# A change to a kernel

A Trainium2 kernel in Tile. Each change is traced through the code before it is run; then its result is given, and at the end why.

## The inputs

From the reference program:

~~~python
D_MODEL = 1024
BATCH = 1
SEQ = 512
DEPTH = 2
EXPAND = 2
D_INNER = EXPAND * D_MODEL
CHUNK = 128
NORM_EPS = 1e-6
S5_WIDTH = D_INNER // 2
S5_GROUP = 16
S5_GROUPS = S5_WIDTH // S5_GROUP
S5_STATE = 64
SSD_WIDTH = D_INNER - S5_WIDTH
SSD_HEAD_DIM = 64
SSD_HEADS = SSD_WIDTH // SSD_HEAD_DIM
SSD_GROUPS = 2
SSD_REP = SSD_HEADS // SSD_GROUPS
SSD_STATE = 128
SSD_CONV = 4
SSD_CONV_DIM = SSD_WIDTH + 2 * SSD_GROUPS * SSD_STATE
AB_PROJ = D_INNER + S5_WIDTH + SSD_CONV_DIM + SSD_HEADS
RET_HEADS = 4
RET_QK_DIM = D_MODEL // RET_HEADS
RET_V_DIM = D_INNER // RET_HEADS
RET_PROJ = 2 * RET_HEADS * RET_QK_DIM + 2 * D_INNER
ROPE_BASE = 10000.0
N_EVEN = (DEPTH + 1) // 2
N_ODD = DEPTH // 2
kernel_name = 's5_ssd_retention_hybrid'
F32 = jnp.float32
_first_inputs = setup_inputs
_narrow_inputs = setup_inputs
~~~

The reference program's inputs, by name, type and shape:

~~~text
x: float32 [1, 512, 1024]
layer_norm_w: float32 [2, 1024]
ab_w_in: float32 [1, 1024, 4624]
s5_lam_re: float32 [1, 64, 64]
s5_lam_im: float32 [1, 64, 64]
s5_log_dt: float32 [1, 64]
s5_b_re: float32 [1, 64, 64, 16]
s5_b_im: float32 [1, 64, 64, 16]
s5_c_re: float32 [1, 64, 16, 64]
s5_c_im: float32 [1, 64, 16, 64]
s5_d: float32 [1, 1024]
s5_glu_w: float32 [1, 1024, 1024]
s5_glu_b: float32 [1, 1024]
ssd_conv_w: float32 [1, 4, 1536]
ssd_conv_b: float32 [1, 1536]
ssd_dt_bias: float32 [1, 16]
ssd_a_log: float32 [1, 16]
ssd_d: float32 [1, 16]
ssd_norm_w: float32 [1, 1024]
ab_w_out: float32 [1, 2048, 1024]
ret_w_in: float32 [1, 1024, 6144]
ret_gn_w: float32 [1, 2048]
ret_gn_b: float32 [1, 2048]
ret_w_out: float32 [1, 2048, 1024]
final_norm_w: float32 [1024]
~~~

## The kernel

This version passes the check below. Parts that the changes do not touch are left out, as marked.

~~~python
import math
from contextlib import ExitStack, contextmanager
import numpy as np
import concourse.bass as bass
import concourse.tile as tile
from concourse import mybir
from concourse.masks import make_identity
from concourse._compat import with_exitstack
F32 = mybir.dt.float32
F32R = mybir.dt.float32r
I32 = mybir.dt.int32
AF = mybir.ActivationFunctionType
ALU = mybir.AluOpType
P = 128
SEQ = 512
D = 1024
KD = D // P
EPS = 1e-6
NC4 = SEQ // P
T5 = 8
NK = SEQ // T5
# ... lines 22 to 36 stand in the diff
LN2_LO = -2.12194440e-4
TWO_PI_1 = 6.28125
TWO_PI_2 = 0.0019350051879882812
TWO_PI_3 = 2.0 * math.pi - 6.28125 - 0.0019350051879882812
@with_exitstack
def trunk_kernel(ctx: ExitStack, tc: tile.TileContext, a: dict, out: bass.AP):
    nc = tc.nc
    vec, act, pool, pe, sp = nc.vector, nc.scalar, nc.gpsimd, nc.tensor, nc.sync
    cp = ctx.enter_context(tc.tile_pool(name="cp", bufs=1))
    wq = ctx.enter_context(tc.tile_pool(name="wq", bufs=2))
    hp = ctx.enter_context(tc.tile_pool(name="hp", bufs=1))
    wp = ctx.enter_context(tc.tile_pool(name="wp", bufs=2))
    tp = ctx.enter_context(tc.tile_pool(name="tp", bufs=1))
    sv = ctx.enter_context(tc.tile_pool(name="sv", bufs=1))
    sm = ctx.enter_context(tc.tile_pool(name="sm", bufs=1))
    pp = ctx.enter_context(tc.tile_pool(name="pp", bufs=4, space=bass.MemoryType.PSUM))
    dp = ctx.enter_context(tc.tile_pool(name="dp", bufs=1, space=bass.MemoryType.DRAM))
    def acc(name):
        return pp.tile([P, 512], F32, name=name, tag="acc", bufs=3)
    def aux(name, tag="a"):
        return pp.tile([P, 512], F32, name=name, tag=tag, bufs=2 if tag == "a" else 3)
    def const(name, shape, src=None):
        t = cp.tile(shape, F32, name=name)
        if src is not None:
            sp.dma_start(t, src)
        return t
    wcount = [0]
    wdma = {}
    def after(name):
        return tc.issue_after(wdma[name])
    @contextmanager
    def rank(v):
        old = tc.cur_priority
        tc.cur_priority = v
        yield
        tc.cur_priority = old
    def rank_w():
        wcount[0] += 1
        return rank(-2000000 + 20 * wcount[0])
    def rank_e():
        return rank(-1000000 + 20 * wcount[0])
    def ld_w(src, name, halves=1, ahead=0):
        raw = wp.tile([P, KD, P], F32, name=name + "w", tag="raw", bufs=3)
        with rank(tc.cur_priority - ahead):
# ... lines 81 to 88 stand in the diff
                act.activation(h[:, k:k + n], raw[:, k:k + n], AF.Copy)
                vec.tensor_tensor(lo[:, k:k + n], raw[:, k:k + n], h[:, k:k + n].bitcast(F32), op=ALU.subtract)
        return h, lo
    def mm3(ps, w, xh, xl, ks=range(KD), start=True, stop=True):
        wh, wl = w
        ks = list(ks)
        for i, k in enumerate(ks):
            pe.matmul(ps, wh[:, k, :], xh[k], start=start and i == 0, stop=False)
            pe.matmul(ps, wh[:, k, :], xl[k], start=False, stop=False)
            pe.matmul(ps, wl[:, k, :], xh[k], start=False, stop=stop and i == len(ks) - 1)
    def split(src, th, tl):
        act.activation(th, src, AF.Copy)
        vec.tensor_tensor(tl, src, th.bitcast(F32), op=ALU.subtract)
    lnw = const("lnw", [P, 2, KD])
    ident = cp.tile([P, P], F32, name="ident")
    make_identity(nc, ident)
    ones = cp.tile([P, 1], F32, name="ones")
    vec.memset(ones, 1.0)
    def rsqrt_col(parts, n, name):
        r = sm.tile([P, 8], F32, name=name, tag="rs_col", bufs=2)
        st, ms, ms8, y, t, u = (r[:, i:i + 1] for i in range(6))
        vec.tensor_scalar(st, parts[0], n * EPS, None, op0=ALU.add)
        for p in parts[1:-1]:
            vec.tensor_tensor(st, st, p, op=ALU.add)
        vec.tensor_scalar(ms, st, parts[-1], 1.0 / n, op0=ALU.add, op1=ALU.mult)
        vec.tensor_scalar(y.bitcast(I32), ms.bitcast(I32), 1, None, op0=ALU.logical_shift_right)
        vec.tensor_scalar(ms8, ms, -1.0 / 8192, None, op0=ALU.mult)
        vec.tensor_scalar(y.bitcast(I32), y.bitcast(I32), -1.0, 1597463007.0, op0=ALU.mult, op1=ALU.add)
        vec.scalar_tensor_tensor(t, y, y, ms, op0=ALU.mult, op1=ALU.mult)
        vec.scalar_tensor_tensor(u, t, -3.0, y, op0=ALU.add, op1=ALU.mult)
        vec.scalar_tensor_tensor(t, u, u, ms, op0=ALU.mult, op1=ALU.mult)
        vec.scalar_tensor_tensor(y, t, -12.0, u, op0=ALU.add, op1=ALU.mult)
        vec.scalar_tensor_tensor(t, y, y, ms8, op0=ALU.mult, op1=ALU.mult)
        vec.scalar_tensor_tensor(u, t, 768.0 / 8192, y, op0=ALU.add, op1=ALU.mult)
        return u
    def rsqrt_small(y, ss, n, name, w=4):
        ms = sm.tile([P, w], F32, name=name + "ms", tag="rs_ms", bufs=2, padded_shape=[P, 4])
        vec.tensor_scalar(ms, ss, 1.0 / n, EPS, op0=ALU.mult, op1=ALU.add)
        yi = sm.tile([P, w], I32, name=name + "yi", tag="rs_yi", bufs=2, padded_shape=[P, 4])
        vec.tensor_scalar(yi, ms.bitcast(I32), 1, None, op0=ALU.logical_shift_right)
        vec.tensor_scalar(yi, yi, -1.0, 1597463007.0, op0=ALU.mult, op1=ALU.add)
        cur = yi.bitcast(F32)
        for it in range(3):
            t = sm.tile([P, w], F32, name=f"{name}t{it}", tag="rs_t", bufs=2, padded_shape=[P, 4])
# ... lines 133 to 136 left out
    def rstd(sqs, n, name, bc):
        ps = aux(name + "ps")
        for c in range(NC4):
            for i, s in enumerate(sqs):
                pe.matmul(ps[:, c:c + 1], s[:, c * P:(c + 1) * P], ones,
                          start=i == 0, stop=i == len(sqs) - 1)
        y = sm.tile([P, 4], F32, name=name + "y", tag="rs_y", bufs=4)
        rsqrt_small(y, ps[:, 0:4], n, name)
        pb = aux(name + "pb")
        for c in range(NC4):
            pe.transpose(pb[:, c * P:(c + 1) * P], y[:, c:c + 1].broadcast_to([P, P]), ident)
        act.activation(bc, pb, AF.Copy)
        return y
    def t(tag, name, dt=F32, n=SEQ):
        return (hp if tag in ("x", "m") else tp).tile([P, n], dt, name=name, tag=tag, bufs=BUFS[tag], padded_shape=[P, SEQ + 4 if tag == "p" else SEQ])
    def f(name, shape, dt=F32):
        return tp.tile(shape, dt, name=name, tag="f", bufs=BUFS["f"])
    def big(name, shape):
        return tp.tile(shape, F32, name=name, tag="big", bufs=1)
# ... lines 156 to 169 stand in the diff
            return raw
        def mm1(ps, raw, x):
            for k in range(KD):
                pe.matmul(ps, raw[:, k, :], x[k], start=k == 0, stop=k == KD - 1)
        def proj(src, name, tag="acc", ahead=0):
            ps = acc(name) if tag == "acc" else aux(name, tag)
            if name in SPLIT:
                mm3(ps, ld_w(src, name, ahead=ahead), xh, xl)
            else:
                mm1(ps, ld_raw(src, name, ahead), xn)
            return ps
        warm = aux("warm", "b")
        with rank(-4000000):
            for i in range(WARM):
                pe.matmul(warm[:, 0:P], ones.broadcast_to([P, P]), ones.broadcast_to([P, P]), start=True, stop=True)
            act.activation(sv.tile([P, 1], F32, name="warm_act"), ones, AF.Copy)
        rbc = cp.tile([P, SEQ], F32, name="rbc0")
        with rank(-3000000):
            s5pr = t("m", "s5p", n=192).rearrange("p (i w) -> p i w", w=64)
            sp.dma_start(s5pr, a["s5p"])
            sp.dma_start(lnw, a["lnw"])
            w0 = []
            for k in range(KD):
                sp.dma_start(xs[k], a["xT"][k])
                if k == 0:
                    w0 += [ld_raw(a["w_u"][m], f"u{m}") for m in range(1)]
            w0 += [ld_raw(a["w_u"][m], f"u{m}") for m in range(1, 2)]
            for k in range(KD):
                q = t("p", f"xq{k}")
                act.activation(q, xs[k], AF.Square)
                act.activation(xs[k], xs[k], AF.Identity, scale=lnw[:, 0, k:k + 1])
                if k:
                    vec.tensor_tensor(sq[0], sq[0], q, op=ALU.add)
                sq.append(q)
            pu = [acc(f"u{m}") for m in range(2)]
            for k in range(KD):
                pe.matmul(pu[0], w0[0][:, k, :], xs[k], start=k == 0, stop=k == KD - 1)
            rstd(sq[:1], D, "rs0", rbc)
# ... lines 208 to 227 stand in the diff
                if m > 1:
                    act.activation(ud, sd, AF.Copy)
                else:
# ... lines 231 to 293 stand in the diff
            g = t("v", f"cva{m}")
            with rank_e():
                act.activation(g, ps, AF.Identity, scale=cvw[:, m, 3:4], bias=cvw[:, m, 4:5])
                for j in range(2, -1, -1):
                    d = 3 - j
                    vec.scalar_tensor_tensor(g[:, d:], ps[:, 0:SEQ - d], cvw[:, m, j:j + 1], g[:, d:],
# ... lines 300 to 312 stand in the diff
                pe.matmul(ps_cb[:, gr * P:(gr + 1) * P], bT[gr][:, cs], cT[gr][:, cs], start=True, stop=True)
            cbn = t("s", f"cbn{c}").rearrange("p (i g l) -> p i g l", i=2, g=2)
            cbm, bn = cbn[:, 0], cbn[:, 1]
            vec.tensor_tensor(cbm, ps_cb[:, 0:256].rearrange("p (g l) -> p g l", g=2),
                              tri.unsqueeze(1).broadcast_to([P, 2, P]), op=ALU.mult)
            if c < NC4 - 1:
                ps_b = aux(f"pb{c}", "b")
                for gr in range(2):
                    pe.transpose(ps_b[:, gr * P:(gr + 1) * P], bT[gr][:, cs], ident)
                act.activation(bn.rearrange("p g l -> p (g l)"), ps_b[:, 0:256], AF.Copy)
            for gr in range(2):
                hs = slice(8 * gr, 8 * gr + 8)
                xdt = t("v", f"xdt{c}{gr}").rearrange("p (h d) -> p h d", d=64)
                ps_x = aux(f"px{c}{gr}", "b")
                for i in range(4):
# ... lines 328 to 357 stand in the diff
                                             ps_y[:, pr * P:(pr + 1) * P], op0=ALU.mult, op1=ALU.add)
                if c == 0:
                    prev[gr] = t("s", f"prev{gr}")
                    act.activation(prev[gr], ps_s, AF.Copy)
                elif c < NC4 - 1:
                    h_ = prev[gr].rearrange("p (h d) -> p h d", d=64)
                    vec.tensor_tensor(h_, h_, cd[:, c, hs].unsqueeze(2).broadcast_to([P, 8, 64]), op=ALU.mult)
                    vec.tensor_tensor(prev[gr], prev[gr], ps_s, op=ALU.add)
        z_d = dp.tile([16, P, SEQ], F32, name="z_d")
        def gate_in(m):
            ps = proj(a["w_za" if m >= 8 else "w_zb"][m % 8], f"z{m}", ahead=AZ)
            with rank_e():
                zt = t("p", f"z{m}s")
                act.activation(zt, ps, AF.Silu if m in SILU_Z else AF.Copy)
                sp.dma_start(z_d[m], zt)
        y5h, y5l, za = [None] * 8, [None] * 8, [None] * 8
        ybh, ybl = [None] * 8, [None] * 8
        def glu_in(m):
            if za[m - m % 2] is None:
                zp = f(f"za{m}r", [P, 2, SEQ])
                za[m - m % 2:m - m % 2 + 2] = [zp[:, 0], zp[:, 1]]
            zt = za[m]
            sp.dma_start(zt, z_d[8 + m])
# ... lines 381 to 387 stand in the diff
            if m // 2 in GELU_P:
                act.activation(y, y, AF.Gelu_apprx_tanh)
            (pool if m in POOL_Z else vec).tensor_tensor(zt, zt, y, op=ALU.mult)
            split(y, h, lo)
            y5h[m], y5l[m] = h, lo
        def ssd_norm(gr):
            yb = xbc[0:8]
            sqs = []
            for i in range(4):
                m = 4 * gr + i
                zt = t("p", f"zb{m}r")
                sp.dma_start(zt, z_d[m])
                if m not in SILU_Z:
                    act.activation(zt, zt, AF.Silu)
                pool.tensor_tensor(yb[m], yb[m], zt, op=ALU.mult)
                act.activation(zt, yb[m], AF.Square)
                if i:
                    pool.tensor_tensor(sqs[0], sqs[0], zt, op=ALU.add)
                sqs.append(zt)
            rg = t("m", f"rg{gr}")
            rstd(sqs[:1], 512, f"rsg{gr}", rg)
            for i in range(4):
                m = 4 * gr + i
                vec.scalar_tensor_tensor(yb[m], yb[m], chp[:, 1, m:m + 1], rg, op0=ALU.mult, op1=ALU.mult)
# ... lines 412 to 422 stand in the diff
            mm3(ps, ld_w(a["w_glu"][m], f"gl{m}"), y5h, y5l)
            with rank_e():
                sg = t("p", f"sg{m}")
                act.activation(sg, ps, AF.Sigmoid, bias=chp[:, 3, m:m + 1])
                vec.tensor_tensor(sg, sg, za[m], op=ALU.mult)
                h, lo = t("x", f"yah{m}", F32R), t("x", f"yal{m}", F32R)
# ... lines 429 to 449 stand in the diff
        eng.tensor_tensor(t1, xr, yr, op=ALU.mult)
        eng.tensor_tensor(t2, xi, yi, op=ALU.mult)
        eng.tensor_tensor(orr, t1, t2, op=ALU.subtract)
        eng.tensor_tensor(t1, xr, yi, op=ALU.mult)
        eng.tensor_tensor(t2, xi, yr, op=ALU.mult)
        eng.tensor_tensor(oi, t1, t2, op=ALU.add)
    def s5_params(pr):
        W = 64
        cnt = [0]
        scr = [t("m", f"s5scr{i}").rearrange("p (i w) -> p i w", w=W) for i in range(3)]
        scr2 = t("m", "s5scr3").rearrange("p (i w) -> p i w", w=2 * W)
        def s():
# ... lines 462 to 480 left out
        sf, em = exp_parts(pr[:, 2, :])
        dt = s()
        vec.tensor_tensor(dt, em, sf, op=ALU.add)
        lr = s()
        vec.tensor_scalar(lr, pr[:, 0, :], -1e-4, None, op0=ALU.min)
        li = pr[:, 1, :]
        xa = s()
        vec.tensor_tensor(xa, lr, dt, op=ALU.mult)
        sf, em = exp_parts(xa)
        mag = s()
        vec.tensor_tensor(mag, em, sf, op=ALU.add)
# ... lines 492 to 494 left out
        vec.tensor_tensor(th, li, dt, op=ALU.mult)
        n = s()
        vec.tensor_scalar(n, th, 0.5 / math.pi, MAGIC, op0=ALU.mult, op1=ALU.add)
        vec.tensor_scalar(n, n, MAGIC, None, op0=ALU.subtract)
        for cst in (TWO_PI_1, TWO_PI_2, TWO_PI_3):
            vec.scalar_tensor_tensor(th, n, -cst, th, op0=ALU.mult, op1=ALU.add)
        hh = scr2[:, 0]
        vec.tensor_scalar(hh[:, 0:W], th, 0.5, None, op0=ALU.mult)
        vec.scalar_tensor_tensor(n, hh[:, 0:W], -1.0, hh[:, 0:W], op0=ALU.mult, op1=ALU.max)
        vec.tensor_scalar(hh[:, W:], n, -1.0, 0.5 * math.pi, op0=ALU.mult, op1=ALU.add)
        zz = scr2[:, 1]
        vec.tensor_tensor(zz, hh, hh, op=ALU.mult)
# ... lines 507 to 511 left out
        vec.scalar_tensor_tensor(qq, qq, 1.0, hh, op0=ALU.add, op1=ALU.mult)
# ... lines 513 to 519 left out
        vec.tensor_tensor(nr, cm_, mag, op=ALU.mult)
        vec.tensor_tensor(nr, nr, em1, op=ALU.add)
        vec.tensor_scalar(pw[:, 0, 0, :], nr, 1.0, None, op0=ALU.add)
        den, t1, t2 = s(), s(), s()
        vec.tensor_tensor(den, lr, lr, op=ALU.mult)
        vec.tensor_tensor(t1, li, li, op=ALU.mult)
        vec.tensor_tensor(den, den, t1, op=ALU.add)
        vec.reciprocal(den, den)
# ... lines 528 to 530 left out
        vec.tensor_tensor(t1, nr, lr, op=ALU.mult)
        vec.tensor_tensor(t2, ai, li, op=ALU.mult)
        vec.tensor_tensor(t1, t1, t2, op=ALU.subtract)
        vec.tensor_tensor(cf[:, 0, :], t1, den, op=ALU.mult)
        vec.tensor_tensor(t1, ai, lr, op=ALU.mult)
        vec.tensor_tensor(t2, nr, li, op=ALU.mult)
        vec.tensor_tensor(t1, t1, t2, op=ALU.add)
# ... lines 538 to 540 left out
        for n_ in (1, 2, 4):
            base = pw[:, n_ - 1, :, :]
            sh_ = [P, n_, W]
            cmul(vec, (pw[:, n_:2 * n_, 0, :], pw[:, n_:2 * n_, 1, :]),
                 (pw[:, 0:n_, 0, :], pw[:, 0:n_, 1, :]),
                 (base[:, 0, :].unsqueeze(1).broadcast_to(sh_), base[:, 1, :].unsqueeze(1).broadcast_to(sh_)),
                 sh_, "pw", (cm1[:, 0:n_, :], cm2[:, 0:n_, :]))
        al = f("s5al", [P, 8, 2, 32])
        sb = [P, 8, 32]
        cmul(vec, (al[:, :, 0, :], al[:, :, 1, :]),
             (pw[:, :, 0, 32:64], pw[:, :, 1, 32:64]),
             (cf[:, 0, 32:64].unsqueeze(1).broadcast_to(sb), cf[:, 1, 32:64].unsqueeze(1).broadcast_to(sb)),
             sb, "al", (cm1[:, :, 0:32], cm2[:, :, 0:32]))
        pws = sv.tile([P, 2, 8, 2, 32], F32, name="s5pws")
        pool.memset(pws[:, :, 0, 0, :], 1.0)
        pool.memset(pws[:, :, 0, 1, :], 0.0)
        for par in range(2):
            q = slice(64 * par, 64 * par + 64)
            act.activation(pws[0:64, par, 1:8], pw[q, 0:7, :, 0:32], AF.Copy)
            for c in range(2):
                act.activation(pws[64:128, par, 1:8, c], pw[q, 0:7, c, 0:32], AF.Copy, scale=1.0 - 2.0 * c)
        al_d = dp.tile([8, 2, 64, 2, 32], F32, name="al_d")
        for h in range(2):
            sp.dma_start(al_d[:, :, :, h].rearrange("k c x f -> x (k c) f"),
                         al[64 * h:64 * h + 64].rearrange("p k c f -> p (k c) f"))
        m8 = sv.tile([P, 32], F32, name="s5m8")
        vec.tensor_tensor(m8, mag[:, 0:32], mag[:, 0:32], op=ALU.mult)
        for _ in range(2):
            vec.tensor_tensor(m8, m8, m8, op=ALU.mult)
        rot = big("rot", [P, 2, 32, NK])
# ... lines 571 to 588 left out
        for _ in range(3):
# ... lines 590 to 593 left out
        while n < NK:
# ... lines 595 to 597 left out
            for k0 in range(0, n, 16):
                nn = min(16, n - k0)
                sh = [P, 32, nn]
                cc, cs_ = (lv[:, i].unsqueeze(2).broadcast_to(sh) for i in range(2))
                xr, xi = (rot[:, i, :, k0:k0 + nn] for i in range(2))
# ... lines 603 to 608 left out
    def s5_setup(s5):
        kd = dp.tile([4, P, 2, 256], F32, name="kd")
        zt = f("s5z", [P, 2, P])
        pool.memset(zt, 0.0)
        for j in range(4):
            sp.dma_start(kd[j, :, :, 0:P], zt)
        cf = s5["cf"]
        sH = [P, 16, 16]
        bAh, bd = [], []
        for ci in range(2):
            x = t("m", f"s5bA{ci}").rearrange("p (g c) -> p g c", c=16)
            sp.dma_start(x, a["s5bA"][:, ci])
            bAh.append(x)
        cm = t("m", "s5cm").rearrange("p (i g c) -> p i g c", i=2, c=16)
        for gh in range(2):
            gl = slice(16 * gh, 16 * gh + 16)
            c0 = cf[:, 0, gl].unsqueeze(2).broadcast_to(sH)
            c1 = cf[:, 1, gl].unsqueeze(2).broadcast_to(sH)
            d = [t("m", f"s5bd{gh}{par}").rearrange("p (g c) -> p g c", c=32) for par in range(2)]
            for par in range(2):
                pool.memset(d[par][:, :, 16 - 16 * par:32 - 16 * par], 0.0)
            for ci in range(2):
                pool.tensor_tensor(cm[:, 0], c0, bAh[ci][:, gl], op=ALU.mult)
                pool.tensor_tensor(cm[:, 1], c1, bAh[1 - ci][:, gl], op=ALU.mult)
                for par in range(2):
                    q = slice(64 * par, 64 * par + 64)
                    pool.tensor_tensor(d[par][64 * ci:64 * ci + 64, :, 16 * par:16 * par + 16], cm[q, ci], cm[q, 1 - ci],
                                       op=ALU.subtract if ci else ALU.add)
            bd.append(d)
        y_d = dp.tile([8, P, SEQ], F32, name="y_d")
        o_d = dp.tile([4, 4, P, SEQ], F32, name="o_d")
        eye, dK = const("eye", [P, 16], a["eye"]), const("dK", [P, 8], a["dK"])
        s5.update(eye=eye, dK=dK, kd=kd, bd=bd, y_d=y_d, o_d=o_d, X={}, U={}, y={}, os={})
    def s5_state(s5, u_d, j):
        rot = s5["rot"]
        U = f(f"U{j}", [P, 16, NK])
        for tt in range(T5):
            sp.dma_start(U[16 * tt:16 * tt + 16],
                         u_d[tt, 256 * j:256 * j + 256, :].rearrange("(g c) k -> c g k", c=16))
        pss = [aux(f"S{j}{c}") for c in range(2)]
        for par in range(2):
            g0 = 16 * j + 8 * par
            al, b, tm = (f(f"{n}{j}{par}", [P, 2, 8, 2, 32]) for n in ("al", "b", "tm"))
            for tt in range(T5):
                src = s5["al_d"][T5 - 1 - tt, :, g0:g0 + 8].rearrange("c g h f -> c (g h f)")
                sp.dma_start(al[16 * tt:16 * tt + 16].rearrange("p c g h f -> p c (g h f)"),
                             src.partition_broadcast(16))
            sp.dma_start(b, a["s5bP"][j, par])
# ... lines 657 to 670 left out
        act.activation(mg, s5["m8"][:, g8].unsqueeze(2).broadcast_to([P, 8, NK]), AF.Copy)
# ... lines 672 to 688 left out
        X = (gt[0], mg)
# ... lines 690 to 693 left out
        s5["X"][j], s5["U"][j] = X, U
    def s5_kern(s5, j):
        pws, kd, bd = (s5[k] for k in ("pws", "kd", "bd"))
        sh = [P, 4, T5, 16]
        s5["os"][j] = []
        o_d = s5["o_d"]
        ct = t("m", f"ct{j}").rearrange("p (i r g c) -> p i r g c", i=2, r=2, c=16)
        sp.dma_start(ct, a["s5c"][j])
        for hf in range(2):
            gs = slice(8 * j + 4 * hf, 8 * j + 4 * hf + 4)
            os = []
            for par in range(2):
                o, tm = t("m", f"O{j}{hf}{par}"), t("m", f"ot{j}{hf}{par}")
                for c, x in enumerate((o, tm)):
                    pool.tensor_tensor(x.rearrange("p (g k c) -> p g k c", g=4, c=16),
                                       ct[:, c, par, 4 * hf:4 * hf + 4].unsqueeze(2).broadcast_to(sh),
                                       pws[:, par, :, c, gs].rearrange("p k g -> p g k").unsqueeze(3).broadcast_to(sh),
                                       op=ALU.mult)
                pool.tensor_tensor(o, o, tm, op=ALU.add)
                sp.dma_start(o_d[j, 2 * hf + par], o)
                os.append(o.rearrange("p (g l) -> p g l", g=4))
            s5["os"][j].append(os)
    def s5_taps(s5, j):
        kd, bd = s5["kd"], s5["bd"]
        ps_k = aux(f"K{j}")
        for hf, os in enumerate(s5["os"][j]):
            for i in range(4):
                gp = 8 * j + 4 * hf + i
                for par in range(2):
                    pe.matmul(ps_k[32 * i:32 * i + 32, hf * P:(hf + 1) * P], bd[gp // 16][par][:, gp % 16, :],
                              os[par][:, i], start=par == 0, stop=par == 1)
        ks = t("m", f"ks{j}", n=2 * P).rearrange("p (g l) -> p g l", g=2)
        act.activation(ks.rearrange("p g l -> p (g l)"), ps_k[:, 0:256], AF.Copy)
        for hf in range(2):
            vec.scalar_tensor_tensor(ks[:, hf, 0:16], s5["eye"], s5["dK"][:, 2 * j + hf:2 * j + hf + 1],
                                     ks[:, hf, 0:16], op0=ALU.mult, op1=ALU.add)
        sp.dma_start(kd[j, :, :, P:], ks)
    def s5_out(s5, j):
        kd, y_d, X, U = s5["kd"], s5["y_d"], s5["X"][j], s5["U"][j]
        O = []
        for qt in range(4):
            o = t("m", f"Or{j}{qt}")
            sp.dma_start(o, s5["o_d"][j, qt])
            O.append(o.rearrange("p (g l) -> p g l", g=4))
        Tp = []
        for hf in range(2):
            x = f(f"T{j}{hf}", [P, 8, P])
            for tt in range(T5):
                src = kd[j, :, hf, P - 16 * tt:2 * P - 16 * tt].rearrange("(q c) l -> c q l", c=16)
                sp.dma_start(x[16 * tt:16 * tt + 16], src)
            Tp.append(x)
        ysb = [t("m", f"ysb{j}{th}").rearrange("p (t i c) -> p t i c", t=4, c=16) for th in range(2)]
        for hf in range(2):
            ps_y = aux(f"Y{j}{hf}")
            for i in range(4):
                for par in range(2):
                    q = slice(64 * par, 64 * par + 64)
                    dst = ps_y[q, i * P:(i + 1) * P]
# ... lines 752 to 754 left out
            for th in range(2):
                act.activation(ysb[th][:, :, 4 * hf:4 * hf + 4, :],
                               ps_y.rearrange("p (i t c) -> p t i c", i=4, t=T5)[:, 4 * th:4 * th + 4], AF.Copy)
        y = [t("m", f"y5{j}{par}") for par in range(2)]
        for th in range(2):
            ps_t = aux(f"Yt{j}{th}")
            for i in range(4):
                pe.transpose(ps_t[:, i * P:(i + 1) * P], ysb[th][:, i].rearrange("p i c -> p (i c)"), ident)
            for par in range(2):
                act.activation(y[par].rearrange("p (k t) -> p t k", t=T5)[:, 4 * th:4 * th + 4, :],
                               ps_t.rearrange("p (t r k) -> p t r k", t=4, r=2)[:, :, par, :],
                               AF.Copy if j in GELU_P else AF.Gelu_apprx_tanh)
        for par in range(2):
            if j in KEEP:
                s5["y"][2 * j + par] = y[par]
            else:
                sp.dma_start(y_d[2 * j + par], y[par])
    def layer1():
        gnp = const("gnp", [P, 2, 16], a["gnp"])
# ... lines 774 to 780 stand in the diff
            w = lnw[:, 1, k:k + 1]
            h, lo, s = t("m", f"hh{k}", F32R), t("m", f"hl{k}", F32R), t("p", f"hs{k}")
            with rank_e():
                act.activation(h, hT[k], AF.Identity, scale=w)
                vec.scalar_tensor_tensor(lo, hT[k], w, h.bitcast(F32), op0=ALU.mult, op1=ALU.subtract)
            act.activation(s, hT[k], AF.Square)
            if k:
                pool.tensor_tensor(sq[0], sq[0], s, op=ALU.add)
            hh.append(h), hl.append(lo), sq.append(s)
        rnat = cp.tile([P, 4], F32, name="rnat")
        y_ = rstd(sq[:1], D, "rs1", rbc)
        vec.tensor_copy(rnat, y_)
        vec.tensor_tensor(cosT, cosT, rbc, op=ALU.mult)
        vec.tensor_tensor(sinT, sinT, rbc, op=ALU.mult)
        def proj(src, name, tag="acc"):
            ps = acc(name) if tag == "acc" else aux(name, tag)
            mm3(ps, ld_w(src, name), hh, hl)
            return ps
        def rot(h, which):
            pe_, po_ = (proj(a["w_qk"][h, which, i], f"qk{h}{which}{i}", "b" if h == 0 and which else "acc")
                        for i in range(2))
            r = []
            for i, (x0, x1, op) in enumerate(((pe_, po_, ALU.subtract), (po_, pe_, ALU.add))):
                t1, t2 = t("v", f"rt{h}{which}{i}"), t("v", f"ru{h}{which}{i}")
                vec.tensor_tensor(t1, x0, cosT, op=ALU.mult)
                vec.tensor_tensor(t2, x1, sinT, op=ALU.mult)
                pool.tensor_tensor(t1, t1, t2, op=op)
                th, tl = t("x", f"rh{h}{which}{i}", F32R), t("x", f"rl{h}{which}{i}", F32R)
                n = SEQ - P if which else SEQ
                split(t1[:, 0:n], th[:, 0:n], tl[:, 0:n])
                r.append((th, tl, t1))
# ... lines 812 to 819 left out
        def qkv(h):
            q = rot(h, 0)
            k = rot(h, 1)
            ps = [acc(f"v{h}{c}") if c < 3 else aux(f"v{h}{c}") for c in range(NC4)]
            for qd in range(4):
                wh, wl = (q.rearrange("p k m -> p (k m)").rearrange("p (i n) -> p i n", n=512)
                          for q in ld_w(a["w_v"][h, qd].rearrange("p i (j m) -> p (i j) m", m=P), f"v{h}{qd}"))
                for c in range(NC4):
                    cs = slice(c * P, (c + 1) * P)
                    for i in range(2):
                        kk = 2 * qd + i
                        pe.matmul(ps[c], hh[kk][:, cs], wh[:, i, :], start=kk == 0, stop=False)
                        pe.matmul(ps[c], hh[kk][:, cs], wl[:, i, :], start=False, stop=False)
                        pe.matmul(ps[c], hl[kk][:, cs], wh[:, i, :], start=False, stop=kk == KD - 1)
            v = []
            for c in range(NC4):
                x = t("v", f"v{h}{c}s")
                mu = sm.tile([P, 1], F32, name=f"mu{h}{c}", tag="mu", bufs=4)
                act.activation(x, ps[c], AF.Identity, scale=rnat[:, c:c + 1], accum_out=mu)
                vec.tensor_scalar(mu, mu, -1.0 / 512, None, op0=ALU.mult)
                if c < NC4 - 1:
                    th, tl = t("x", f"vh{h}{c}", F32R), t("x", f"vl{h}{c}", F32R)
                    act.activation(th, x, AF.Identity, bias=mu)
                    vec.scalar_tensor_tensor(tl, x, mu, th.bitcast(F32), op0=ALU.add, op1=ALU.subtract)
                    v.append((th, tl))
                else:
                    vec.tensor_scalar(x, x, mu, None, op0=ALU.add)
                    v.append((None, None, x))
            sc = []
            for s in range(NC4):
                n = SEQ - s * P
                x = t("m", f"sc{h}{s}")
                pss = aux(f"sc{h}{s}p", "b")
                for i in range(2):
                    mmx(pss[:, 0:n], k[i], q[i], slice(s * P, (s + 1) * P), slice(s * P, SEQ), i == 0, i == 1)
                vec.tensor_tensor(x[:, 0:n], pss[:, 0:n], dect[h][:, 0:n], op=ALU.mult)
                if s < NC4 - 1:
                    th, tl = t("x", f"sh{h}{s}", F32R), t("x", f"sl{h}{s}", F32R)
                    split(x[:, 0:n], th[:, 0:n], tl[:, 0:n])
                    sc.append((th, tl))
                else:
                    sc.append((None, None, x))
            o, sqs = [], []
            for vt in range(4):
                pso = aux(f"o{h}{vt}p", "b")
                for s in range(NC4):
                    n = SEQ - s * P
                    mmx(pso[:, s * P:], v[s], sc[s], slice(vt * P, (vt + 1) * P), slice(0, n), s == 0, s == NC4 - 1)
                if vt % 2 == 0:
                    op = f(f"o{h}{vt}", [P, 2, SEQ])
                x, sx = op[:, vt % 2], t("p", f"os{h}{vt}")
                act.activation(x, pso, AF.Copy)
# ... lines 872 to 874 left out
                o.append(x), sqs.append(sx)
# ... lines 876 to 881 left out
        def gate(h, o):
            yh, yl = [], []
            for vt in range(4):
                m = 4 * h + vt
                ps = proj(a["w_g"][m], f"g{m}")
# ... lines 887 to 891 left out
                split(g, th, tl)
                yh.append(th), yl.append(tl)
            return yh, yl
        o0 = qkv(0)
        o1 = qkv(1)
        g0 = gate(0, o0)
        g1 = gate(1, o1)
        yh, yl = g0[0] + g1[0], g0[1] + g1[1]
        for m in range(KD):
            ps = acc(f"out{m}")
            mm3(ps, ld_w(a["w_o1a"][m], f"out{m}"), yh, yl)
            with rank_e():
                vec.tensor_tensor(hT[m], hT[m], ps, op=ALU.add)
        o2 = qkv(2)
        o3 = qkv(3)
        fin = [[t("v", f"fin{c}{i}") for i in range(2)] for c in range(NC4)]
        for c in range(NC4):
            for i in range(2):
                pst = aux(f"ft{c}{i}")
                for k in range(4):
                    pe.transpose(pst[:, k * P:(k + 1) * P], hT[4 * i + k][:, c * P:(c + 1) * P], ident)
                act.activation(fin[c][i], pst, AF.Copy)
        fnw = [t("v", f"fnw{i}") for i in range(2)]
        g2 = gate(2, o2)
        for i in range(2):
            with after("g11"):
                sp.dma_start(fnw[i], a["fnw"][:, i * 512:(i + 1) * 512])
        g3 = gate(3, o3)
        yh, yl = g2[0] + g3[0], g2[1] + g3[1]
        ss = sv.tile([P, NC4, 4], F32, name="ss")
# ... lines 922 to 927 left out
        psn = [acc(f"on{c}") if c < 3 else aux(f"on{c}") for c in range(NC4)]
        for kq in range(4):
            wh, wl = (q.rearrange("p k m -> p (k m)").rearrange("p (i n) -> p i n", n=512)
                      for q in ld_w(a["w_o1b"][0, kq].rearrange("p i (j m) -> p (i j) m", m=P), f"on{kq}"))
            for c in range(NC4):
                cs = slice(c * P, (c + 1) * P)
# ... lines 934 to 941 left out
        for kq in range(4):
            raw = wp.tile([P, 2, 512], F32, name=f"om{kq}w", tag="raw", bufs=3)
# ... lines 944 to 949 left out
        for c in range(NC4):
            cs = slice(c * P, (c + 1) * P)
            ps = acc(f"om{c}")
            parts = (full,) if c < NC4 - 1 else (slice(0, 256), slice(256, 512))
# ... lines 954 to 970 left out
def _layout(i):
# ... lines 972 to 978 left out
    r["w_u"] = _tiles(w[:, 2048:3072], KD, 8)
# ... lines 980 to 1003 left out
    r["w_o0"] = _tiles(x(i["ab_w_out"])[0], 16, 8).reshape(8, P, 2, 8, P).transpose(0, 2, 1, 3, 4)
# ... lines 1005 to 1017 left out
    dec = np.stack([np.where(dd >= 0, (1.0 - 2.0 ** (-5.0 - h)) ** np.maximum(dd, 0) / 16.0, 0.0)
# ... lines 1019 to 1035 left out
~~~

## The check

Each version is built for the chip and then run in the instruction-level simulator with its race detector on. The run must end, and the outputs must be finite and agree with the reference within bounds. A version can fail by a data race, a semaphore race, a deadlock, NaN or inf, wrong values, a read of memory that it has not written, or a refusal by the build. The simulator fills memory that was never written with NaN and refuses most reads of bytes that still belong to an earlier tile. Tile gives a tile its slot at its first write; tiles of one tag take their slots in the order in which the code first writes them, while other ready work may be reordered; a deadlock over slots is found when the kernel is built. The race detector takes semaphore waits and drains, with what follows from them, as order. Queue order serves between TensorE's matmuls and transposes, except in the row-tile case below; on another engine it does not order a compute instruction's write after an earlier compute instruction's read, whatever the distance. It also counts as data races, when nothing orders them, two engines on one PSUM bank and 32-partition quadrant, reads included; two matmuls from different row tiles of one tiling mode into one bank and quadrant; and two Pool instructions in which different Q7 cores both read or both write the same 16 partitions, the cores being counted from each operand's start partition. A wait on an engine's compute instruction covers its earlier compute instructions. Most reads of SBUF or PSUM bytes last written under another tensor's name are refused, padding included.

## Change 1, to the kernel above

~~~diff
--- before.py
+++ after.py
@@ -22,15 +22,15 @@
 BUFS = {'x': 16, 'v': 17, 'm': 20, 's': 4, 'p': 5, 'f': 8}
 POOL_P = ((1, 1), (2, 1), (3, 1))
 WARM = 11
-SPLIT = [f"z{m}" for m in range(16)] + ["xbc5", "xbc4", "xbc6", "xbc7"]
-SILU_Z = (4, 1, 9, 10, 6, 11, 0, 15, 12, 14, 13, 5)
+SPLIT = [f"z{m}" for m in range(16)] + [f"u{m}" for m in range(2, 8)]
+SILU_Z = tuple(range(8, 16))
 GELU_P = ()
 AX, AZ = 200, 600
 KEEP = (2, 3)
 POOL_Z = (7,)
 VEC_X = ((0, 0), (1, 0), (0, 1), (1, 1))
-ORDER = """x10 b0 x8 d0 x11 a0 x9 k0 a1 x0 b1 x1 z9 x2 k1 x3 z11 z2 a2 b2 x5 z8 x7 k2 z10 x4 a3 x6 b3 s0 z0 k3 c0 z14 s1
- c1 c2 z1 z3 z15 p0 z4 p1 s2 z12 p4 c3 z5 p2 z13 p6 s3 p3 p7 z6 p5 n0 z7 n1"""
+ORDER = """x8 x10 d0 x9 x11 q0 x0 x1 x2 x3 e0 b0 x4 x5 x6 x7 w0 a0 s0 u2 u3 k0 b1 s1 z0 z1 a1 c0 s2 z2 z3 u4 u5 k1 b2
+ s3 z4 z5 a2 c1 z6 z7 n0 n1 u6 u7 k2 b3 a3 c2 o0 o1 z8 z9 z10 z11 k3 o2 o3 c3 z12 z13 z14 z15 o4 o5 p0 p1 p2 p3 o6 o7 p4 p5 p6 p7"""
 MAGIC = 12582912.0
 LOG2E = 1.4426950408889634
 LN2_HI = 0.693359375
@@ -81,8 +81,8 @@
             wdma[name] = sp.dma_start(raw, src).ins
         return split_w(raw, name, halves)
     def split_w(raw, name, halves=1):
-        h = wq.tile([P, KD, P], F32R, name=name + "h", tag="wh", bufs=3)
-        lo = wq.tile([P, KD, P], F32R, name=name + "l", tag="wl", bufs=3)
+        h = wq.tile([P, KD, P], F32R, name=name + "h", tag="wh", bufs=2)
+        lo = wq.tile([P, KD, P], F32R, name=name + "l", tag="wl", bufs=2)
         n = KD // halves
         with rank_w():
             for k in range(0, KD, n):
@@ -156,14 +156,14 @@
     hT = []
     def layer0():
         sq = []
-        xn = [t("v", f"xn{k}") for k in range(KD)]
+        xn = [t("x", f"xn{k}") for k in range(KD)]
         xs = [t("m", f"x{k}") for k in range(KD)]
         xh, xl = [], []
         wr = [0]
         def ld_raw(src, name, ahead=0):
             tag = ("raw", "wh", "wl")[wr[0] % 3]
             wr[0] += 1
-            raw = (wp if tag == "raw" else wq).tile([P, KD, P], F32, name=name + "w", tag=tag, bufs=3)
+            raw = (wp if tag == "raw" else wq).tile([P, KD, P], F32, name=name + "w", tag=tag, bufs=3 if tag == "raw" else 2)
             wcount[0] += 1
             with rank(tc.cur_priority - ahead):
                 wdma[name] = sp.dma_start(raw, src).ins
@@ -208,20 +208,19 @@
             mm1(pu[1], w0[1], xs)
             for k in range(KD):
                 vec.tensor_tensor(xn[k], xs[k], rbc, op=ALU.mult)
-        for k in range(KD):
-            h, lo = t("x", f"xh{k}", F32R), t("x", f"xl{k}", F32R)
-            split(xn[k], h, lo)
-            xh.append(h), xl.append(lo)
+        tri = const("tri", [P, P], a["tri"])
+        hpar = const("hpar", [P, 2, 16], a["hpar"])
+        cvw = const("cvw", [P, 12, 5], a["cvw"])
+        chp = const("chp", [P, 4, KD], a["chp"])
+        s5 = {}
         u_d = dp.tile([T5, D, NK], F32, name="u_d")
-        for m in range(8):
-            if m == 0:
-                s5 = s5_params(s5pr)
-            if m == 5:
-                tri = const("tri", [P, P], a["tri"])
-                hpar = const("hpar", [P, 2, 16], a["hpar"])
-                cvw = const("cvw", [P, 12, 5], a["cvw"])
-                chp = const("chp", [P, 4, KD], a["chp"])
-            ps = proj(a["w_u"][m], f"u{m}", "b" if 3 <= m < 6 else "acc") if m > 1 else pu[m]
+        def parts(_):
+            for k in range(KD):
+                h, lo = t("x", f"xh{k}", F32R), t("x", f"xl{k}", F32R)
+                split(xn[k], h, lo)
+                xh.append(h), xl.append(lo)
+        def s5_in(m):
+            ps = proj(a["w_u"][m], f"u{m}") if m > 1 else pu[m]
             with rank_e():
                 us = t("p", f"us{m}")
                 ud, sd = us.rearrange("p (t k) -> p t k", t=T5), ps.rearrange("p (k t) -> p t k", t=T5)
@@ -231,63 +230,70 @@
                     vec.tensor_tensor(ud, sd, rbc.rearrange("p (k t) -> p t k", t=T5), op=ALU.mult)
                 sp.dma_start(u_d[:, m * P:(m + 1) * P, :].rearrange("t c k -> c t k"),
                              us.rearrange("p (t k) -> p t k", t=T5))
-        ps_dt = acc("dt")
-        raw = wp.tile([P, KD, 16], F32, name="dtw", tag="raw", bufs=3, padded_shape=[P, KD, P])
-        sp.dma_start(raw, a["w_dt"])
-        for k in range(KD):
-            pe.matmul(ps_dt[0:16], raw[:, k], xn[k], start=k == 0, stop=k == KD - 1)
+        def s5_begin(_):
+            s5.update(s5_params(s5pr))
+            s5_setup(s5)
+        s5_in(0)
+        s5_in(1)
         sA = [P, NC4, 16]
-        vT = t("s", "vT")[0:16]
-        dtt = t("s", "dtt")[:, 0:384].rearrange("p (i c h) -> p i c h", i=6, c=NC4)
-        with rank_e():
-            act.activation(vT, ps_dt[0:16], AF.Copy)
-        ps_v = aux("ps_v")
-        for c in range(NC4):
-            pe.transpose(ps_v[:, c * 16:(c + 1) * 16], vT[:, c * P:(c + 1) * P], ident[0:16, 0:16])
-        v = dtt[:, 0]
-        vec.tensor_tensor(v, ps_v[:, 0:64].rearrange("p (c i) -> p c i", c=NC4),
-                          hpar[:, 0, :].unsqueeze(1).broadcast_to(sA), op=ALU.add)
-        e = dtt[:, 1]
-        vec.scalar_tensor_tensor(e, v, -1.0, v, op0=ALU.mult, op1=ALU.max)
-        act.activation(e, e, AF.Exp, scale=-1.0)
-        ea = sv.tile([P, 16], F32, name="ea")
-        act.activation(ea, hpar[:, 1, :], AF.Exp)
-        s_ = dtt[:, 2]
-        vec.tensor_scalar(s_, e, 2.0, None, op0=ALU.add)
-        vec.reciprocal(s_, s_)
-        vec.tensor_tensor(s_, s_, e, op=ALU.mult)
-        z = dtt[:, 3]
-        vec.tensor_tensor(z, s_, s_, op=ALU.mult)
-        q = dtt[:, 4]
-        vec.tensor_scalar(q, z, 1.0 / 15, None, op0=ALU.mult)
-        for n in (13, 11, 9, 7, 5, 3):
-            vec.scalar_tensor_tensor(q, q, 1.0 / n, z, op0=ALU.add, op1=ALU.mult)
-        vec.scalar_tensor_tensor(q, q, 1.0, s_, op0=ALU.add, op1=ALU.mult)
-        vec.tensor_scalar(v, v, 0.0, None, op0=ALU.max)
         dtn = sv.tile(sA, F32, name="dtn")
-        vec.scalar_tensor_tensor(dtn, q, 2.0, v, op0=ALU.mult, op1=ALU.add)
-        da = dtt[:, 5]
-        vec.scalar_tensor_tensor(da, dtn, -1.0, ea.unsqueeze(1).broadcast_to(sA), op0=ALU.mult, op1=ALU.mult)
+        dda = sv.tile(sA, F32, name="dda")
+        def steps(_):
+            ps_dt = acc("dt")
+            raw = wp.tile([P, KD, 16], F32, name="dtw", tag="raw", bufs=3, padded_shape=[P, KD, P])
+            sp.dma_start(raw, a["w_dt"])
+            for k in range(KD):
+                pe.matmul(ps_dt[0:16], raw[:, k], xn[k], start=k == 0, stop=k == KD - 1)
+            vT = t("s", "vT")[0:16]
+            dtt = t("s", "dtt")[:, 0:384].rearrange("p (i c h) -> p i c h", i=6, c=NC4)
+            with rank_e():
+                act.activation(vT, ps_dt[0:16], AF.Copy)
+            ps_v = aux("ps_v")
+            for c in range(NC4):
+                pe.transpose(ps_v[:, c * 16:(c + 1) * 16], vT[:, c * P:(c + 1) * P], ident[0:16, 0:16])
+            v = dtt[:, 0]
+            vec.tensor_tensor(v, ps_v[:, 0:64].rearrange("p (c i) -> p c i", c=NC4),
+                              hpar[:, 0, :].unsqueeze(1).broadcast_to(sA), op=ALU.add)
+            e = dtt[:, 1]
+            vec.scalar_tensor_tensor(e, v, -1.0, v, op0=ALU.mult, op1=ALU.max)
+            act.activation(e, e, AF.Exp, scale=-1.0)
+            ea = sv.tile([P, 16], F32, name="ea")
+            act.activation(ea, hpar[:, 1, :], AF.Exp)
+            s_ = dtt[:, 2]
+            vec.tensor_scalar(s_, e, 2.0, None, op0=ALU.add)
+            vec.reciprocal(s_, s_)
+            vec.tensor_tensor(s_, s_, e, op=ALU.mult)
+            z = dtt[:, 3]
+            vec.tensor_tensor(z, s_, s_, op=ALU.mult)
+            q = dtt[:, 4]
+            vec.tensor_scalar(q, z, 1.0 / 15, None, op0=ALU.mult)
+            for n in (13, 11, 9, 7, 5, 3):
+                vec.scalar_tensor_tensor(q, q, 1.0 / n, z, op0=ALU.add, op1=ALU.mult)
+            vec.scalar_tensor_tensor(q, q, 1.0, s_, op0=ALU.add, op1=ALU.mult)
+            vec.tensor_scalar(v, v, 0.0, None, op0=ALU.max)
+            vec.scalar_tensor_tensor(dtn, q, 2.0, v, op0=ALU.mult, op1=ALU.add)
+            vec.scalar_tensor_tensor(dda, dtn, -1.0, ea.unsqueeze(1).broadcast_to(sA), op0=ALU.mult, op1=ALU.mult)
         nacs = sv.tile(sA, F32, name="nacs")
-        dcd = sv.tile([P, 2, NC4, 16], F32, name="dcd")
-        ds, cd = dcd[:, 0], dcd[:, 1]
+        dcd = sv.tile([P, 3, NC4, 16], F32, name="dcd")
+        ds, cd, ec = dcd[:, 0], dcd[:, 1], dcd[:, 2]
         at_d = dp.tile([NC4, 16, P], F32, name="at_d")
         def decay(_):
             ps_a = aux("ps_a")
-            pe.matmul(ps_a[:, 0:64], tri, da.rearrange("p c h -> p (c h)"), start=True, stop=True)
-            pe.matmul(ps_a[:, 64:128], ones.broadcast_to([P, P]), da.rearrange("p c h -> p (c h)"), start=True, stop=True)
+            pe.matmul(ps_a[:, 0:64], tri, dda.rearrange("p c h -> p (c h)"), start=True, stop=True)
+            pe.matmul(ps_a[:, 64:128], ones.broadcast_to([P, P]), dda.rearrange("p c h -> p (c h)"), start=True, stop=True)
             vec.tensor_scalar(nacs.rearrange("p c h -> p (c h)"), ps_a[:, 0:64], -1.0, None, op0=ALU.mult)
             vec.tensor_tensor(ds.rearrange("p c h -> p (c h)"), ps_a[:, 64:128], nacs.rearrange("p c h -> p (c h)"), op=ALU.add)
             vec.tensor_copy(cd.rearrange("p c h -> p (c h)"), ps_a[:, 64:128])
+            vec.tensor_copy(ec.rearrange("p c h -> p (c h)"), ps_a[:, 0:64])
             dcf = dcd.rearrange("p i c h -> p (i c h)")
             act.activation(dcf, dcf, AF.Exp)
+            vec.tensor_tensor(ds, ds, dtn, op=ALU.mult)
             ps_at = aux("ps_at")
             for c in range(NC4):
-                pe.matmul(ps_at[0:16, c * P:(c + 1) * P], da[:, c, :], tri, start=True, stop=True)
+                pe.matmul(ps_at[0:16, c * P:(c + 1) * P], dda[:, c, :], tri, start=True, stop=True)
             aT = t("s", "aT")[0:16].rearrange("p (c l) -> p c l", c=NC4)
             vec.tensor_copy(aT.rearrange("p c l -> p (c l)"), ps_at[0:16])
             sp.dma_start(at_d.rearrange("c h l -> h c l"), aT)
-        s5_setup(s5)
         xbc = [None] * 12
         def conv(m):
             ps = proj(a["w_xbc"][m], f"xbc{m}", ahead=AX)
@@ -300,13 +306,9 @@
                                              op0=ALU.mult, op1=ALU.add)
             act.activation(g, g, AF.Silu)
             xbc[m] = g
-        y_d = s5["y_d"]
         prev = [None, None]
-        ssdb = []
         def ssd(c):
-            if c == 0:
-                ssdb.append(big("ssdb", [P, 4, 8, P]))
-            sb, yb, bT, cT = ssdb[0], xbc[0:8], xbc[8:10], xbc[10:12]
+            yb, bT, cT = xbc[0:8], xbc[8:10], xbc[10:12]
             cs = slice(c * P, (c + 1) * P)
             ps_cb = aux(f"cb{c}", "b")
             for gr in range(2):
@@ -328,30 +330,32 @@
                     pe.transpose(ps_x[:, i * P:(i + 1) * P], xbc[4 * gr + i][:, cs], ident)
                 vec.tensor_tensor(xdt, ps_x.rearrange("p (h d) -> p h d", d=64),
                                   dtn[:, c, hs].unsqueeze(2).broadcast_to([P, 8, 64]), op=ALU.mult)
-                abc = sb[:, 2 * gr]
-                sp.dma_start(abc, at_d[c, hs, :].partition_broadcast(P))
-                dec = sb[:, 2 * gr + 1]
-                for i in range(8):
-                    act.activation(dec[:, i, :], abc[:, i, :], AF.Abs, bias=nacs[:, c, 8 * gr + i:8 * gr + i + 1])
-                act.activation(dec, dec, AF.Exp, scale=-1.0)
-                vec.tensor_tensor(dec, dec, cbm[:, gr, :].unsqueeze(1).broadcast_to([P, 8, P]), op=ALU.mult)
                 if c < NC4 - 1:
                     xds = t("v", f"xds{c}{gr}")
-                    pool.tensor_tensor(xds.rearrange("p (h d) -> p h d", d=64), xdt,
-                                       ds[:, c, hs].unsqueeze(2).broadcast_to([P, 8, 64]), op=ALU.mult)
+                    vec.tensor_tensor(xds.rearrange("p (h d) -> p h d", d=64), ps_x.rearrange("p (h d) -> p h d", d=64),
+                                      ds[:, c, hs].unsqueeze(2).broadcast_to([P, 8, 64]), op=ALU.mult)
                     ps_s = aux(f"st{c}{gr}", "b")
                     pe.matmul(ps_s, bn[:, gr, :], xds, start=True, stop=True)
                 if c > 0:
-                    act.activation(abc, abc, AF.Exp)
-                    pool.tensor_tensor(abc, abc, cT[gr][:, cs].unsqueeze(1).broadcast_to([P, 8, P]), op=ALU.mult)
+                    ps_o = aux(f"yo{c}{gr}", "b")
+                    pe.matmul(ps_o, cT[gr][:, cs], prev[gr], start=True, stop=True)
+                    yo = t("v", f"yos{c}{gr}")
+                    vec.tensor_tensor(yo.rearrange("p (h d) -> p h d", d=64), ps_o.rearrange("p (h d) -> p h d", d=64),
+                                      ec[:, c, hs].unsqueeze(2).broadcast_to([P, 8, 64]), op=ALU.mult)
+                dec = tp.tile([P, 8, P], F32, name=f"dec{c}{gr}", tag="g", bufs=3)
+                sp.dma_start(dec, at_d[c, hs, :].partition_broadcast(P))
+                for i in range(8):
+                    act.activation(dec[:, i, :], dec[:, i, :], AF.Abs, bias=nacs[:, c, 8 * gr + i:8 * gr + i + 1])
+                act.activation(dec, dec, AF.Exp, scale=-1.0)
+                vec.tensor_tensor(dec, dec, cbm[:, gr, :].unsqueeze(1).broadcast_to([P, 8, P]), op=ALU.mult)
                 ps_y = aux(f"y{c}{gr}", "b")
                 for pr in range(4):
+                    if c > 0:
+                        pe.matmul(ps_y[:, pr * P:(pr + 1) * P], yo[:, pr * P:(pr + 1) * P], ident, start=True, stop=False)
                     for hh in range(2):
                         i = 2 * pr + hh
-                        o = ps_y[64 * hh:64 * hh + 64, pr * P:(pr + 1) * P]
-                        pe.matmul(o, xdt[:, i, :], dec[:, i, :], start=True, stop=c == 0)
-                        if c > 0:
-                            pe.matmul(o, prev[gr][:, 64 * i:64 * i + 64], abc[:, i, :], start=False, stop=True)
+                        pe.matmul(ps_y[64 * hh:64 * hh + 64, pr * P:(pr + 1) * P], xdt[:, i, :], dec[:, i, :],
+                                  start=c == 0, stop=True)
                 for pr in range(4):
                     m = 4 * gr + pr
                     vec.scalar_tensor_tensor(yb[m][:, cs], xbc[m][:, cs], chp[:, 0, m:m + 1],
@@ -381,7 +385,7 @@
             y = s5["y"].get(m)
             if y is None:
                 y = t("m", f"y5{m}r")
-                sp.dma_start(y, y_d[m])
+                sp.dma_start(y, s5["y_d"][m])
             h, lo = t("m", f"y5h{m}", F32R), t("m", f"y5l{m}", F32R)
             if 8 + m not in SILU_Z:
                 act.activation(zt, zt, AF.Silu)
@@ -412,11 +416,21 @@
                 h, lo = t("v", f"ybh{m}", F32R), t("s" if m == 7 else "v", f"ybl{m}", F32R)
                 split(yb[m], h, lo)
                 ybh[m], ybl[m] = h, lo
+        h_d = dp.tile([KD, P, SEQ], F32, name="h_d")
+        def out_b(m):
+            ps = acc(f"ob{m}")
+            mm3(ps, ld_w(a["w_o0"][m, 1], f"ob{m}"), ybh, ybl)
+            with rank_e():
+                x = t("p", f"hb{m}")
+                with after(f"ob{m}"):
+                    sp.dma_start(x, a["xT"][m])
+                vec.tensor_tensor(x, ps, x, op=ALU.add)
+                sp.dma_start(h_d[m], x)
         stage = dict(a=lambda j: s5_state(s5, u_d, j), b=lambda j: s5_kern(s5, j), c=lambda j: s5_out(s5, j),
-                     k=lambda j: s5_taps(s5, j), d=decay, s=ssd, x=conv, z=gate_in, p=glu_in, n=ssd_norm)
+                     k=lambda j: s5_taps(s5, j), d=steps, e=decay, q=s5_begin, w=parts, u=s5_in,
+                     s=ssd, x=conv, z=gate_in, p=glu_in, n=ssd_norm, o=out_b)
         for o in ORDER.split():
             stage[o[0]](int(o[1:]))
-        yb = xbc[0:8]
         yah, yal = [], []
         for m in range(8):
             ps = acc(f"gl{m}")
@@ -429,21 +443,16 @@
                 split(sg, h, lo)
             yah.append(h), yal.append(lo)
         for m in range(KD):
-            ps = acc(f"ob{m}")
-            mm3(ps, ld_w(a["w_o0"][m, 1], f"ob{m}"), ybh, ybl)
+            ps = acc(f"oa{m}")
+            mm3(ps, ld_w(a["w_o0"][m, 0], f"oa{m}"), yah, yal)
             with rank_e():
                 if m % 2 == 0:
                     xp = f(f"h{m}", [P, 2, SEQ])
                 x = xp[:, m % 2]
-                with after(f"ob{m}"):
-                    sp.dma_start(x, a["xT"][m])
+                with after(f"oa{m}"):
+                    sp.dma_start(x, h_d[m])
                 vec.tensor_tensor(x, ps, x, op=ALU.add)
                 hT.append(x)
-        for m in range(KD):
-            ps = acc(f"oa{m}")
-            mm3(ps, ld_w(a["w_o0"][m, 0], f"oa{m}"), yah, yal)
-            with rank_e():
-                vec.tensor_tensor(hT[m], hT[m], ps, op=ALU.add)
     def cmul(eng, o, x, y, shape, name, conj_tmp):
         (orr, oi), (xr, xi), (yr, yi) = o, x, y
         t1, t2 = conj_tmp
@@ -774,7 +783,7 @@
         tab = big("tab", [P, 8, SEQ])
         cosT, sinT, rbc = tab[:, 0], tab[:, 1], tab[:, 6]
         dect = [tab[:, 2 + h] for h in range(4)]
-        with after("ob4"):
+        with after("oa0"):
             sp.dma_start(tab[:, 0:6], a["tab"])
         hh, hl, sq = [], [], []
         for k in range(KD):
~~~

### Trace

1. Inventory, in diff order.
   - Constants: `SPLIT` becomes all z plus u2..u7. `SILU_Z` becomes 8..15. `ORDER` is rewritten and gains stages q, e, w, u and o. `BUFS` is unchanged, with `'x': 16`.
   - `split_w` and `ld_raw`: tags `wh` and `wl` go from 3 slots to 2.
   - `layer0`: `xn` (8 tiles) moves from tag "v" to tag "x".
   - The `xh`/`xl` splits move into `parts` (w0). The u projections move into `s5_in`, the S5 set-up into `s5_begin`, and the dt computation into `steps`.
   - `da` becomes `dda` in `sv`. `dcd` grows to three planes with `ec`. `ds` is multiplied by `dtn`.
   - `ssd`: `ssdb` (tag "big") goes and `dec` comes (tag "g", 3 slots). The inter-chunk term goes through `ps_o`, `yo` and an identity matmul.
   - `out_b` writes `h_d` in DRAM. The tail loop adds `oa` to the reloaded `h_d`. The `after` on the `tab` load moves to "oa0".

2. `ORDER` and names. x8 x10 d0 x9 x11 come before q0. The convs need `xn` (written in the prologue) and `cvw` (now loaded before any stage). d0 needs `hpar`, loaded at the same place. e0 needs `dda` from d0 and `tri`. b0 needs `pws` and `bd`, which q0 fills through `s5.update` and `s5_setup`. u2 needs `xh`, which w0 fills. a0 reads `u_d` rows 0..255, written by `s5_in(0)` and `s5_in(1)`; a1 comes after u3, a2 after u5, a3 after u7. Names and DRAM rows are in order.

3. Weight slots. `ld_raw` rotates over raw, wh and wl. u0 and u1 take raw and wh. Each weight is released by its own eight matmuls, and `split_w` takes one wh and one wl per projection. Two slots of each serve the sequence, because no projection holds more than one pair.

4. Decay algebra. `ec` copies `ps_a[:, 0:64]`, the cumulative sum, before the joint Exp, so `ec` = exp(acs). `ds` = exp(total - acs), then times `dtn`. `xds` = `ps_x` × `ds` equals the former `xdt` × decay. `ps_o` has `cT` as lhsT [n, l] and `prev` [n, 512] as rhs, giving [l, hd], scaled per l by `ec`. `yo` times `ident` gives [hd, l]. The values match the former `abc` term. In `ssd`, `ps_o` reads `prev[gr]` before the later multiply by `cd`, and the tile dependency keeps that order.

5. PSUM flags in `ps_y`. Does `start=True` on a full 128-column output harm neighbours? For pr=0, c>0: the identity matmul clears the bank's bits and sets its own 128 columns. The two 64-partition matmuls then add with `start=c == 0` = False. For pr=1 the clear comes after the pr=0 sums are complete, and nothing adds to them again. pr=3 is alike. At c=0 each 64-partition matmul starts its own group. All use K=128, so there is one row tile. This closes.

6. Tag "s" (4 slots): vT, dtt, aT, cbn0, prev0, prev1, cbn1 and so on. At cbn1, the two `prev` tiles and the finished cbn0 leave room. Tag "v" (17) in `ssd`: 12 `xbc`, then xdt, xds and yo make 15, so two more fit before any release. This closes too.

7. Space. Removed: 2 × 4096 = 8192 bytes from wh and wl. Added: 3 × 4096 = 12288 for "g", 256 for `dda` and 256 for the third plane of `dcd`. Net +4608. Listed new totals:
   - cp about 3936; wh+wl 16384; x 32768; m 40960; raw 12288
   - v 34816; s 8192; p 10400; f 32768; big 16384; g 12288
   - sv about 5920; sm about 512

   The sum is about 227616, against 229376 active bytes. Some tiles of `s5_params` stand in left-out lines, so the total cannot be completed. The 208 KiB usable figure in the Trainium skill's SBUF page is already exceeded by the previous version's same sum (about 223008), so it is not the bound applied here. The margin is narrow and undecided.

8. Tag "x", 16 slots. The first eight first writes are `vec.tensor_tensor(xn[k], xs[k], rbc, op=ALU.mult)`, giving 8 live tiles. The readers of `xn` are the non-split convs through `mm1`, the dt matmuls, and `split(xn[k], h, lo)` in w0. All convs and d0 precede w0, so each `xn[k]` can be released once its own split has run.

9. Running `parts` by hand, with `h, lo = t("x", ...), t("x", ...)` and `split(xn[k], h, lo)`:
   - k=0: live 8, plus xh0 and xl0 = 10; xn0 then ends, 9.
   - k=1: 11, then 10. k=2: 12, then 11. k=3: 13, then 12.
   - k=4: 14, then 13. k=5: 15, then 14.
   - k=6: xh6 and xl6 bring it to 16; xn6 ends, 15.
   - k=7: xh7 takes slot 16. Live are xh0..7, xl0..6 and xn7, exactly 16. xl7 still needs a slot.

10. Can anything free a slot for xl7? Its first write is `vec.tensor_tensor(tl, src, th.bitcast(F32), op=ALU.subtract)` with `src` = xn7, so xn7 is released only after this very instruction. The `xh`/`xl` tiles are read by the `mm3` calls of u2..u7 and z0..z15. Each call runs over all eight k and reads xl[7], and the last reader of every tile is z15. Those matmuls cannot complete without xl7. Giving the convs or d0 a different position in the schedule frees no further tile, since xn0..xn6 are already counted as released. The wait is circular: xl7 waits for a slot, xn7's release waits for the write of xl7, and the others wait for z15, which waits for xl7.

11. Is the count upset by slots being given at first write? No. The `xn` writes must precede the splits that read them, and tag order puts them first. Sixteen slots against 15 split tiles plus xn7 hold on every schedule. In the previous version `xn` sat in "v", and the 16 split tiles exactly filled "x".

12. Remaining places. `out_b` writes `h_d[m]` for m=0..7 (o0..o7) before the tail reads it. Its operands `ybh`/`ybl` are complete after n0 and n1, which precede o0. `with after("oa0")` names a DMA that `ld_w` recorded. No fault there.

13. Weighing. The "x" shortage of one slot is certain on every schedule and is found when the slots are assigned at build. The space total is only a possible refusal. Forecast: the build reports a deadlock over tag "x" at the last split in w0.

Verdict before the run: it deadlocks (chance of passing: 3 in 100).

### Result

The version deadlocked.

~~~text
DeadlockException: Deadlock detected!
Tile xl7_862 (needed by I-864, InstTensorTensor from kernel.py::101) is waiting for a slot of tag 'x' of pool 'hp' (bufs=16); all of that tag's slots are held by xh0_833, xh1_837, xh2_841, xh3_845, xh4_849, xh5_853, xh6_857, xh7_861, xl0_834, xl1_838, xl2_842, xl3_846, xl4_850, xl5_854, xl6_858, xn7_96.
Tile z0h_1274 (needed by I-1276, InstActivation from kernel.py::89) is waiting for a slot of tag 'wh' of pool 'wq' (bufs=2); all of that tag's slots are held by u2h_1057, u3h_1091.
Tile z3w_1663 (needed by I-1664, InstDMACopy from kernel.py::81) is waiting for a slot of tag 'raw' of pool 'wp' (bufs=3); all of that tag's slots are held by z0w_1272, z1w_1306, z2w_1629.
If the tiles on a line above must be live at the same time, raise bufs= for their tag or give some of them another tag.
  line 1042, in kernel: nc = _build(arrays)
  line 1036, in _build: with tile.TileContext(nc, schedule_with_timeline_sim=True) as tc:
~~~

## Trying a fix

Steps 9 and 10 found it: `xl7_862`, written by I-864 at line 101, needs a seventeenth slot of "x" while the sixteen holders include `xn7_96`, its own source. The "wh" and "raw" lines follow from the stalled u2 and u3. One source tile must leave "x".

~~~diff
--- before.py
+++ after.py
@@ -157,5 +157,5 @@
     def layer0():
         sq = []
-        xn = [t("x", f"xn{k}") for k in range(KD)]
+        xn = [t("v" if k == KD - 1 else "x", f"xn{k}") for k in range(KD)]
         xs = [t("m", f"x{k}") for k in range(KD)]
         xh, xl = [], []
~~~

With xn7 in "v", the last split needs 16 slots of "x", exactly its count. Before w0, "v" holds twelve conv tiles and xn7, 13 of 17, and xn7 ends before s0. No byte is added, whereas a seventeenth "x" slot would add 2048 to step 7's narrow total. Slot counts in left-out lines, that total and later stages hidden by the deadlock remain risks, but the printed counts favour a pass. Chance of passing: 84 in 100.

The patched version passed the check.

The pass confirms that `xn[7]` out of "x" cures the fault for the check, and that the space total and the other slot counts hold; the patched version was not run on a chip. No order is added and nothing of the change is lost except that `xn[7]` stays in "v", as before it. The try says only that one source tile must leave "x", which is too loose. With another single `xn` tile in "v" and xn7 still in "x", the last split would still need xh0..7, xl0..7 and xn7, that is 17 slots. The earlier sources have already been released by then. By count a seventeenth slot of "x" would also hold them, but its 2048 bytes more would take step 7's sum to about 229664, above the 229376 active bytes; no run tested either.

## Why change 1 failed

The rule comes from the message together with the code: a tile keeps its slot until its last reader has run, so a source and both its split results must hold slots together at the last split. Before change 1 these lines were protected because all of `xn` sat in "v", and the 16 split tiles had the 16 slots of "x" to themselves.

On a chip. The build stops while the instructions are being ordered, so no program exists and nothing reaches a chip.

The trace in hindsight. Steps 9 and 10 decided it: the hand count ends with "Live are xh0..7, xl0..6 and xn7, exactly 16", which is the holder list of the message, and step 10 shows that the release of xn7 needs the write of xl7.

Step 7 rested partly on left-out lines, in `s5_params`, and left the space total open. The patched version changes no tag's slot count or size, so its pass settles that doubt, and also step 3's two slots for `wh` and `wl`. It showed no second fault.

To carry over. When a change moves source tiles into the tag of the tiles split from them, count the live slots at the last split, where the source and both results must be held together while every earlier result waits for a reader that needs them all.
